# A change to a kernel

A Trainium2 kernel in Tile for eight cores. Each change is traced through the code before it is run; then its result is given, and at the end why.

## The inputs

From the reference program:

~~~python
D_MODEL = 1024
BATCH = 1
SEQ = 1024
DEPTH = 2
DIFF_HEADS = 4
DIFF_QK_DIM = 32
DIFF_V_DIM = 2 * DIFF_QK_DIM
ATTN_BLOCK = 128
DIL_HEADS = 6
DIL_HEAD_DIM = 64
DIL_PATTERNS = ((128, 1), (512, 4), (2048, 16))
DIL_BLOCK = 128
SSD_HEADS = 6
SSD_HEAD_DIM = 64
SSD_GROUPS = 2
SSD_HEADS_PER_GROUP = SSD_HEADS // SSD_GROUPS
SSD_STATE = 128
SSD_CONV = 4
SSD_CHUNK = 128
SSD_INNER = SSD_HEADS * SSD_HEAD_DIM
SSD_XBC = SSD_INNER + 2 * SSD_GROUPS * SSD_STATE
DIFF_WIDTH = DIFF_HEADS * DIFF_V_DIM
DIL_WIDTH = DIL_HEADS * DIL_HEAD_DIM
MIX_WIDTH = DIFF_WIDTH + DIL_WIDTH + SSD_INNER
IN_SIZES = (DIFF_HEADS * 2 * DIFF_QK_DIM, DIFF_HEADS * 2 * DIFF_QK_DIM, DIFF_WIDTH,
            DIL_WIDTH, DIL_WIDTH, DIL_WIDTH,
            SSD_INNER, SSD_XBC, SSD_HEADS)
IN_WIDTH = sum(IN_SIZES)
IN_OFFSETS = tuple(sum(IN_SIZES[:i + 1]) for i in range(len(IN_SIZES) - 1))
D_FF = 2816
FFN_CONV = 3
ROPE_THETA = 10000.0
NORM_EPS = 1e-6
~~~

The reference program's inputs, by name, type and shape, before any split over the cores:

~~~text
x: bfloat16 [1, 1024, 1024]
pre_mix_norm: bfloat16 [2, 1024]
w_in: bfloat16 [2, 1024, 3206]
diff_lambda: bfloat16 [2, 4, 32]
diff_head_norm: bfloat16 [2, 64]
ssd_conv_w: bfloat16 [2, 4, 896]
ssd_conv_b: bfloat16 [2, 896]
ssd_dt_bias: bfloat16 [2, 6]
ssd_A_log: bfloat16 [2, 6]
ssd_D: bfloat16 [2, 6]
ssd_norm: bfloat16 [2, 384]
w_out: bfloat16 [2, 1024, 1024]
post_mix_norm: bfloat16 [2, 1024]
pre_ffn_norm: bfloat16 [2, 1024]
ffn_up: bfloat16 [2, 1024, 5632]
ffn_conv_w: bfloat16 [2, 3, 5632]
ffn_conv_b: bfloat16 [2, 5632]
ffn_down: bfloat16 [2, 2816, 1024]
post_ffn_norm: bfloat16 [2, 1024]
~~~

## The kernel

This version passes the check below. Parts that the changes do not touch are left out, as marked.

~~~python
import math
from contextlib import ExitStack
import numpy as np
import ml_dtypes
import concourse.bass as bass
from concourse import mybir
BF = mybir.dt.bfloat16
HF = mybir.dt.float16
F32 = mybir.dt.float32
A = mybir.AluOpType
F = mybir.ActivationFunctionType
X = mybir.AxisListType.X
PSUM = bass.MemoryType.PSUM
GROUPS = [list(range(8))]
D = 1024
S = 1024
DFF = 2816
FC = 352
FT = (128, 128, 96)
NEG = -1.0e30
EPS = 1e-6
bf16 = ml_dtypes.bfloat16
DBG = None
def input_shard_spec():
    return {"x": (None, ("core_a", "core_b", "hbm"), None)}
def _tables():
# ... lines 27 to 31 left out
    for t in range(2):
# ... lines 33 to 43 left out
        perm[t, r ^ half, r] = 1.0
    def mult(dist, t):
        if t == 0:
            return (dist >= 0).astype(np.int64)
        c = ((dist <= 128).astype(np.int64) + ((dist % 4 == 0) & (dist <= 512)) + ((dist % 16 == 0) & (dist <= 2048)))
        return np.where(dist >= 0, c, 0)
# ... lines 50 to 56 left out
    fsq = np.stack([(r[:, None] <= r[None, :]), (r[:, None] > r[None, :]), np.ones((128, 128))], axis=1)
# ... lines 58 to 68 left out
def kernel(tc, ins, outs):
    nc = tc.nc
    T = {k: nc.inline_tensor(v, name=f"const_{k}") for k, v in _tables().items()}
    pid = nc.sync.partition_id()
    typ = nc.sync.snap(pid // 4)
    SYNC = mybir.DependencyInfo(mybir.DependencyClass.Sync, mybir.DependencyReason.DATA)
    NOSYNC = mybir.DependencyInfo(mybir.DependencyClass.NoSync, mybir.DependencyReason.DATA)
    def dbg(name, ap):
        if DBG is not None:
            DBG(tc, name, ap)
    def after(inst, *prev, info=SYNC):
        for p_ in prev:
            tc.add_manual_dep(inst.ins, p_.ins.name, info, reason="order")
    class Tables:
        cur = None
        load = None
        used = []
    def table(name):
        i = nc.scalar.preload_act_table_set(name)
        after(i, *Tables.used, info=NOSYNC)
        if Tables.load is not None:
            after(i, Tables.load, info=NOSYNC)
        Tables.load, Tables.used = i, []
    def act(out, in_, func, **kw):
        i = nc.scalar.activation(out, in_, func, **kw)
        if func in (F.Exp, F.Ln, F.Silu):
            after(i, Tables.load, info=NOSYNC)
            Tables.used.append(i)
        return i
    EXPSET, SILUSET = "natural_log_exp_and_others", "silu_and_others"
    with ExitStack() as es:
        cp = es.enter_context(tc.tile_pool(name="cp", bufs=1))
        wp = es.enter_context(tc.tile_pool(name="wp", bufs=1))
        hpool = es.enter_context(tc.tile_pool(name="hp", bufs=1))
        sp = es.enter_context(tc.tile_pool(name="sp", bufs=2))
        pb = es.enter_context(tc.tile_pool(name="pb", bufs=3, space=PSUM))
        ps = es.enter_context(tc.tile_pool(name="ps", bufs=2, space=PSUM))
        def big(shape=(128, 1024), dt=F32):
            return pb.tile(list(shape), dt, tag="big", name="big")
        def small(shape, dt=F32):
            return ps.tile(list(shape), dt, tag="sm", name="sm")
        def lnexp(ss, n, cols, tag):
            ln = sp.tile([128, cols], F32, name=f"ln_{tag}")
            act(ln[:], ss, F.Ln, bias=eps[:], scale=1.0 / n)
            rs = sp.tile([128, cols], F32, name=f"rs_{tag}")
            act(rs[:], ln[:], F.Exp, scale=-0.5)
            return rs
        xin = cp.tile([128, D], BF, name="xin")
        nc.sync.dma_start(out=xin[:], in_=ins["x"][0])
        grow = cp.tile([128, 128], BF, name="grow")
        nc.vector.memset(grow[:], 0.0)
        eye = cp.tile([128, 128], HF, name="eye")
        nc.scalar.dma_start(out=eye[:], in_=T["eye"][:])
        ident = eye[:]
        sq = cp.tile([128, 2, 128], BF, name="sq")
        nc.scalar.dma_start(out=sq[:], in_=T["sq"][:])
        causT, identb = (sq[:, i, :] for i in range(2))
        crow = cp.tile([128, 128], BF, name="crow")
        nc.vector.memset(crow[:], 0.0)
# ... lines 128 to 130 left out
        eps = cp.tile([128, 1], F32, name="eps")
        nc.vector.memset(eps[:], EPS)
        one = cp.tile([128, 1], F32, name="one")
# ... lines 134 to 137 left out
        gT = cp.tile([128, 32], F32, name="gT")
        nc.vector.tensor_copy(gT[:], gpt[:])
        W = [dict(), dict()]
        def load_qkv(l, which, *gate):
            if "qkv" not in W[l]:
                W[l]["qkv"] = wp.tile([128, 8, 3, 2, 64], BF, name="wqkv")
            w = W[l]["qkv"]
            src = ins["w_in"][l]
            for i, (d0, e0, e1) in enumerate(((0, 256, 64), (256, 384, 64), (512, 512, 64))):
                if i not in which:
                    continue
                offa = nc.sync.snap(pid * 64 + d0 + typ * (e0 + pid * e1))
                offb = nc.sync.snap(offa + typ * 64)
                for q, o in enumerate((offa, offb)):
                    after(nc.sync.dma_start(out=w[:, :, i, q, :], in_=src[:, bass.ds(o, 64)].rearrange("(k p) c -> p k c", p=128)), *gate)
        def load_ssd(l, *gate):
            w = wp.tile([128, 8, 1286], BF, name="wssd")
            for h in range(2):
                after(nc.sync.dma_start(out=w[:, 4 * h:4 * h + 4, :], in_=ins["w_in"][l, 512 * h:512 * h + 512, 1920:3206].rearrange("(k p) c -> p k c", p=128)), *gate)
            W[l]["ssd"] = w
        def load_out(l, *gate):
            w = wp.tile([128, 8, 1024], BF, name="wout")
            for h in range(2):
                after(nc.sync.dma_start(out=w[:, 4 * h:4 * h + 4, :], in_=ins["w_out"][l, 512 * h:512 * h + 512].rearrange("(k p) c -> p k c", p=128)), *gate)
            W[l]["out"] = w
        def load_up(l, *gate):
            w = wp.tile([128, 8, 2, FC], BF, name="wup")
            for gv in range(2):
                o = nc.sync.snap(pid * FC + gv * DFF)
                after(nc.sync.dma_start(out=w[:, :, gv, :], in_=ins["ffn_up"][l][:, bass.ds(o, FC)].rearrange("(k p) c -> p k c", p=128)), *gate)
            W[l]["up"] = w
        def load_down(l, fp, *gate):
            w = fp.tile([128, 8, 3, 1024], BF, name="wdown")
            for j in range(3):
                n = FT[j]
                after(nc.sync.dma_start(out=w[:n, :, j, :], in_=ins["ffn_down"][l].rearrange("(r c) d -> c r d", r=8)[j * 128:j * 128 + n]), *gate)
            W[l]["down"] = w
        load_qkv(0, (0, 1))
        x = cp.tile([128, D], F32, name="x")
        xb = cp.tile([128, D], BF, name="xin")
        def sumsq(src_halves, tag):
            ss = sp.tile([128, 2], F32, name=f"ss_{tag}")
            for h, s_ in enumerate(src_halves):
                jk = sp.tile([128, 512], BF, name="junk")
                nc.scalar.activation(jk[:], s_, F.Square, accum_out=ss[:, h:h + 1])
            tot = sp.tile([128, 1], F32, name=f"sst_{tag}")
            nc.vector.tensor_add(tot[:], ss[:, 0:1], ss[:, 1:2])
            return tot
        def make_h(ss, goff, xsrc):
            rs = lnexp(ss[:], D, 1, "h")
            xn = sp.tile([128, D], HF, name="xnorm", bufs=1)
            hts = []
            tiles = [hpool.tile([128, 8, 2, 128], HF, name=f"HT{i}") for i in range(4)]
            with tc.collective(replica_groups=GROUPS, shared_outs=[t[:] for t in tiles], sems=4) as cc:
                incs = []
                for h in range(2):
                    c = slice(512 * h, 512 * h + 512)
                    nc.vector.tensor_scalar(xn[:, c], xsrc[:, c], rs[:], None, op0=A.mult)
                    pt = small([128, 4, 128], HF)
                    for k in range(4):
                        nc.tensor.transpose(pt[:, k, :], xn[:, (4 * h + k) * 128:(4 * h + k + 1) * 128], ident)
                    ht = hpool.tile([128, 4, 128], HF, name=f"hT{h}")
                    nc.vector.tensor_mul(ht[:], pt[:], gT[:, goff + 4 * h:goff + 4 * h + 4].unsqueeze(2).broadcast_to([128, 4, 128]))
                    hts.append(ht)
                    for i in (2 * h, 2 * h + 1):
                        incs.append(cc.remote_dma_broadcast_einops(
                            tiles[i][:].rearrange("p r k t -> p r (k t)"),
                            ht[:, 2 * (i % 2):2 * (i % 2) + 2, :].rearrange("p k t -> p (k t)"),
                            remote_sem=cc.sems[i], repeat="R p f -> S p R f"))
                for i in range(4):
                    cc.wait_inc(cc.sems[i], incs[i], acquire=[tiles[i][:]])
                trig = cc.last_trigger
            return hts, tiles, trig
        def allgather(pool, src, n, name, dt=BF):
            t = pool.tile([128, 8, n], dt, name=name)
            with tc.collective(replica_groups=GROUPS, shared_outs=[t[:]], sems=1) as cc:
                inc = cc.remote_dma_broadcast_einops(t[:], src, remote_sem=cc.sems[0], repeat="R p f -> S p R f")
                cc.wait_inc(cc.sems[0], inc, acquire=[t[:]])
                trig = cc.last_trigger
            return t, trig
        def post_norm(pm, gain, last=False):
            ss = sumsq([pm[:, 0:512], pm[:, 512:1024]], "a")
            mg = hpool.tile([128, D], F32, name="mg")
            for h in range(2):
                c = slice(512 * h, 512 * h + 512)
                nc.vector.tensor_mul(mg[:, c], pm[:, c], gain[:, c])
            rs = lnexp(ss[:], D, 1, "p")
            for h in range(2):
                c = slice(512 * h, 512 * h + 512)
                dst = xb if last else x
                nc.vector.scalar_tensor_tensor(dst[:, c], mg[:, c], rs[:], x[:, c], op0=A.mult, op1=A.add)
            if last:
                return None
            return sumsq([x[:, 0:512], x[:, 512:1024]], "b")
        ss = sumsq([xin[:, 0:512], xin[:, 512:1024]], "b")
        H0 = make_h(ss, 0, xin)
        nc.vector.tensor_copy(x[:], xin[:])
        h0 = H0[2]
        gate0 = [h0]
        def load(dst, src, *gate):
            after(nc.sync.dma_start(out=dst, in_=src), *(gate or gate0))
        qsc = cp.tile([128, 1], F32, name="qsc")
        load(qsc[:], T["qsc"][bass.ds(typ, 1)].rearrange("o p b -> (o p) b"))
        perm = cp.tile([128, 128], HF, name="perm")
# ... lines 242 to 244 left out
        tabs = cp.tile([128, 2, S], HF, name="tabs")
        load(tabs[:], T["tabs"][bass.ds(typ, 1)].rearrange("o p a b -> (o p) a b"))
        maskq = cp.tile([128, S], F32, name="maskq")
        load(maskq[:], T["maskq"][bass.ds(typ, 1)].rearrange("o p b -> (o p) b"))
        brow = cp.tile([1, 2, 896], BF, name="brow")
        load(brow[:], ins["ssd_conv_b"][:, :].unsqueeze(0))
        sel = cp.tile([128, 80], F32, name="sel")
        load(sel[:], T["sel"][bass.ds(pid, 1)].rearrange("o b -> (o b)").partition_broadcast(128))
        fsq = cp.tile([128, 3, 128], F32, name="fsq")
        load(fsq[:], T["fsq"][:])
        ones65 = cp.tile([128, 128], HF, name="ones65")
# ... lines 256 to 258 left out
        cT = cp.tile([128, 56], F32, name="cT")
        nc.vector.tensor_copy(cT[:], cpt[:])
        def bcast(name, ap, n, dt=BF):
            t = cp.tile([128, n], dt, name=name)
            load(t[:], ap.partition_broadcast(128))
            return t
        P = [dict(), dict()]
        def load_params(l):
            p = P[l]
            p["dtb"] = bcast(f"dtb{l}", ins["ssd_dt_bias"][l], 6)
            p["al"] = bcast(f"alog{l}", ins["ssd_A_log"][l], 6)
            p["D"] = bcast(f"ssdD{l}", ins["ssd_D"][l], 6)
            p["ssdn"] = bcast(f"ssdn{l}", ins["ssd_norm"][l], 384)
            p["dh"] = bcast(f"dhn{l}", ins["diff_head_norm"][l], 64)
            p["lm"] = bcast(f"lam{l}", ins["diff_lambda"][l].rearrange("a b -> (a b)"), 128)
        def load_norms(l):
            p = P[l]
            p["pmn"] = bcast(f"pmn{l}", ins["post_mix_norm"][l], D)
            p["pfn"] = bcast(f"pfn{l}", ins["post_ffn_norm"][l], D)
            fr = p["fr"] = cp.tile([4, 2, FC], BF, name=f"frow{l}")
            for gv in range(2):
                o = nc.sync.snap(pid * FC + gv * DFF)
                load(fr[0:3, gv, :], ins["ffn_conv_w"][l][:, bass.ds(o, FC)])
                load(fr[3:4, gv, :], ins["ffn_conv_b"][l:l + 1, bass.ds(o, FC)])
        def derive_A(l):
            p = P[l]
            ea = cp.tile([128, 6], F32, name=f"ea{l}")
            act(ea[:], p["al"][:], F.Exp)
            p["A"] = cp.tile([128, 6], F32, name=f"A{l}")
            nc.vector.tensor_scalar_mul(p["A"][:], ea[:], -1.0)
        def derive(l):
            p = P[l]
            li = 0.8 - 0.6 * math.exp(-0.3 * l)
            lp = cp.tile([128, 2, 32], F32, name=f"lp{l}")
            lv = p["lm"][:].rearrange("p (a b c) -> p a b c", a=2, b=2)
            nc.vector.tensor_mul(lp[:], lv[:, :, 0, :], lv[:, :, 1, :])
            ls = cp.tile([128, 2], F32, name=f"ls{l}")
            nc.vector.reduce_sum(ls[:], lp[:], axis=X)
            le = cp.tile([128, 2], F32, name=f"le{l}")
            act(le[:], ls[:], F.Exp)
            p["nlam"] = cp.tile([128, 1], F32, name=f"nlam{l}")
            nc.vector.scalar_tensor_tensor(p["nlam"][:], le[:, 0:1], -1.0, le[:, 1:2], op0=A.mult, op1=A.add)
            nc.vector.tensor_scalar_add(p["nlam"][:], p["nlam"][:], -li)
            p["dhn"] = cp.tile([128, 64], F32, name=f"dhg{l}")
            nc.vector.tensor_scalar_mul(p["dhn"][:], p["dh"][:], 1.0 - li)
            fr = p["fr"]
            pt = small([128, 6, 4], BF)
            t = cp.tile([128, 6, 4], F32, name=f"fT{l}")
            for gv in range(2):
                for j in range(3):
                    n = FT[j]
                    nc.tensor.transpose(pt[:n, 3 * gv + j, :], fr[:, gv, 128 * j:128 * j + n], identb[0:4, 0:4])
            nc.vector.tensor_copy(t[:, 0:6:3, :], pt[:, 0:6:3, :])
            nc.vector.tensor_copy(t[:, 1:6:3, :], pt[:, 1:6:3, :])
            nc.vector.tensor_copy(t[:96, 2:6:3, :], pt[:96, 2:6:3, :])
            p["fT"] = t
        diags = [None, None]
        def make_diags(l, *gate):
            dg = cp.tile([128, 4, 7, 128], HF, name="cdiag")
            for m in range(7):
                w4 = cT[:, 28 * l + m:28 * l + 28:7]
                i_ = nc.gpsimd.tensor_mul(dg[:, :, m, :], ident.unsqueeze(1).broadcast_to([128, 4, 128]), w4.unsqueeze(2).broadcast_to([128, 4, 128]))
                after(i_, *gate, info=NOSYNC)
            diags[l] = dg
        make_diags(0)
        load_params(0)
        global_pool = []
        for l in range(2):
            p, w = P[l], W[l]
            if l == 0:
                hts, HT, trig_h = H0
            else:
                hts, HT, trig_h = make_h(ss, 8, x)
            table(SILUSET)
            mxs = ExitStack()
            mp = mxs.enter_context(tc.tile_pool(name=f"mx{l}", bufs=1, reuse_waits="tile"))
            order = tc.manual_schedule(engines={mybir.EngineType.PE, mybir.EngineType.Activation, mybir.EngineType.DVE})
            order.__enter__()
            wq, wssd = w["qkv"], w["ssd"]
            raw_ = mp.tile([128, 2, S], HF, name="PT", bufs=2)
            raw = [raw_[:, i, :] for i in range(2)]
            qk = [mp.tile([128, S], HF, name=f"qk{i}") for i in range(2)]
            QT, KT = qk
            pqk = []
            mneg = mp.tile([128, 8, 2], F32, name="mneg")
            den = mp.tile([128, 8, 2], F32, name="den")
            osrc = mp.tile([128, 8, 128], HF, name="osrc")
            V = mp.tile([128, 8, 128], HF, name="V")
            def proj_qk(c):
                pq = big((128, 2, 512))
                for k in range(8):
                    for i in range(2):
                        nc.tensor.matmul(pq[:, i, :], lhsT=wq[:, k, i].rearrange("p a b -> p (a b)"), rhs=HT[k // 2][:, 4 * c:4 * c + 4, k % 2, :], start=(k == 0), stop=(k == 7), skip_group_check=True)
                pqk.append(pq)
                cs = slice(512 * c, 512 * c + 512)
                nc.scalar.activation(raw[0][:, cs], pq[:, 0, :], F.Copy, scale=qsc[:])
                nc.scalar.activation(raw[1][:, cs], pq[:, 1, :], F.Copy)
            def rope(c):
                cs = slice(512 * c, 512 * c + 512)
                for i in range(2):
                    pw = small([128, 512])
                    nc.tensor.matmul(pw[:], lhsT=perm[:], rhs=raw[i][:, cs], start=True, stop=True)
                    t1 = mp.tile([128, 512], HF, name="ropet1", bufs=2)
                    nc.vector.tensor_mul(t1[:], raw[i][:, cs], tabs[:, 0, cs])
                    t2 = mp.tile([128, 512], HF, name="ropet2", bufs=2)
                    nc.vector.tensor_mul(t2[:], pw[:], tabs[:, 1, cs])
                    nc.vector.tensor_add(qk[i][:, cs], t1[:], t2[:])
            pvs = []
            def proj_v(c):
                if c == 0:
                    pvs.append(big((128, 8, 128)))
                pv = pvs[0]
                for t in range(4 * c, 4 * c + 4):
                    for k in range(8):
                        nc.tensor.matmul(pv[:, t, :], lhsT=HT[k // 2][:, t, k % 2, :], rhs=wq[:, k, 2].rearrange("p a b -> p (a b)"), start=(k == 0), stop=(k == 7))
                nc.scalar.activation(V[:, 4 * c:4 * c + 4, :], pv[:, 4 * c:4 * c + 4, :], F.Copy)
            Pq, PTs, Sc = {}, {}, {}
            def score(qb):
                n = (qb + 1) * 128
                if n <= 512:
                    b = big((128, 2, 512))
                    pss = [b[:, 0, :], b[:, 1, :]]
                else:
                    pss = [big()[:, :], big()[:, :]]
                for k0 in range(0, n, 512):
                    kn = min(512, n - k0)
                    for a in range(2):
                        nc.tensor.matmul(pss[a][:, k0:k0 + kn], lhsT=QT[64 * a:64 * a + 64, qb * 128:qb * 128 + 128], rhs=KT[64 * a:64 * a + 64, k0:k0 + kn], start=True, stop=True)
                sc = Sc[qb] = mp.tile([128, 2, S], F32, name="sc", bufs=2)
                for a in range(2):
                    nc.vector.tensor_tensor_reduce(out=sc[:, a, :n], in0=pss[a][:, :n], in1=maskq[:, (7 - qb) * 128:], scale=-1.0, scalar=-NEG, op0=A.add, op1=A.min, accum_out=mneg[:, qb, a:a + 1])
            def expo(qb):
                n = (qb + 1) * 128
                sc = Sc.pop(qb)
                pq = Pq[qb] = mp.tile([128, 2, S], HF, name="pq", bufs=3)
                for a in range(2):
                    act(pq[:, a, :n], sc[:, a, :n], F.Exp, scale=-1.0, bias=mneg[:, qb, a:a + 1], accum_out=den[:, qb, a:a + 1])
            def trans(qb):
                pq = Pq.pop(qb)
                nb = qb + 1
                pt = big((128, 2, 8, 128), HF)
                PT = PTs[qb] = mp.tile([128, 2, 8, 128], HF, name="PT", bufs=2)
                for a in range(2):
                    for kb in range(nb):
                        nc.tensor.transpose(pt[:, a, kb, :], pq[:, a, kb * 128:kb * 128 + 128], ident)
                if qb < 2:
                    nc.scalar.activation(PT[:, :, :nb, :], pt[:, :, :nb, :], F.Copy)
                else:
                    nc.scalar.activation(PT[:, 0, :nb, :], pt[:, 0, :nb, :], F.Copy)
                    nc.vector.tensor_copy(PT[:, 1, :nb, :], pt[:, 1, :nb, :])
            def av(qb):
                PT = PTs.pop(qb)
                rd = sp.tile([128, 2, 1], F32, name="rden")
                nc.vector.reciprocal(rd[:], den[:, qb, :].unsqueeze(2))
                po = small([128, 2, 64])
                for a in range(2):
                    for kb in range(qb + 1):
                        nc.tensor.matmul(po[:, a, :], lhsT=PT[:, a, kb, :], rhs=V[:, kb, 64 * a:64 * a + 64], start=(kb == 0), stop=(kb == qb))
                nc.vector.tensor_mul(osrc[:, qb, :].rearrange("p (a d) -> p a d", a=2), po[:], rd[:].broadcast_to([128, 2, 64]))
            def mt(shape, dt_, name):
                return mp.tile(list(shape), dt_, name=name)
            xs = mt([128, 7, 132], HF, "xs")
            siz = mt([128, 384], F32, "siz")
            dtx = mt([128, 6], F32, "dtx")
            cvs = mt([128, 7, 128], HF, "cvs")
            xn = mt([128, 5, 128], HF, "xn")
            xh = xn[:, 0:3, :].rearrange("p a (b c) -> p (a b) c", b=2)
            dt, a_, nab, edt, ldt, tot_ = (mt([128, 6], F32, n_) for n_ in ("dt", "a_", "nab", "edt", "ldt", "tot"))
            ag = mt([128, 6, 128], F32, "ag")
            eac = mt([128, 12], F32, "eac")
            st8 = mt([128, 396], BF, "st8")
            xdt = mt([128, 6, 64], HF, "xdt")
            yd = mt([128, 6, 64], F32, "yd")
            G = mt([128, 6, 128], BF, "G")
            R = {}
            def ssd_proj():
                px = big((128, 8, 128))
                for m in range(7):
                    for k in range(8):
                        nc.tensor.matmul(px[:, m, :], lhsT=wssd[:, k, 384 + m * 128:384 + (m + 1) * 128], rhs=hts[k // 4][:, k % 4, :], start=(k == 0), stop=(k == 7))
                hs = mt([128, 7, 3], HF, "hs")
                nc.vector.tensor_copy(hs[:], px[:, 0:7, 125:128])
                nc.scalar.activation(xs[:, :, 3:131], px[:, 0:7, :], F.Copy)
                R["halo"], _ = allgather(mp, hs[:].rearrange("p a b -> p (a b)"), 21, "halo", HF)
                pz = small([128, 390])
                for k in range(8):
                    nc.tensor.matmul(pz[:, 0:384], lhsT=hts[k // 4][:, k % 4, :], rhs=wssd[:, k, 0:384], start=(k == 0), stop=(k == 7))
                for k in range(8):
                    nc.tensor.matmul(pz[:, 384:390], lhsT=hts[k // 4][:, k % 4, :], rhs=wssd[:, k, 1280:1286], start=(k == 0), stop=(k == 7))
                act(siz[:], pz[:, 0:384], F.Silu)
                nc.vector.tensor_add(dtx[:], pz[:, 384:390], p["dtb"][:])
                nc.vector.scalar_tensor_tensor(nab[:], dtx[:], -1.0, dtx[:], op0=A.mult, op1=A.min)
            def ssd_halo():
                hpd = mt([128, 21, 8], F32, "hpd")
                nc.vector.tensor_mul(hpd[:], R["halo"][:].rearrange("p r f -> p f r"), sel[:, 72:80].unsqueeze(1).broadcast_to([128, 21, 8]))
                with nc.allow_low_precision("one nonzero term"):
                    nc.vector.reduce_sum(xs[:, :, 0:3], hpd[:].rearrange("p (a b) r -> p a b r", a=7), axis=X)
            def ssd_conv():
                pcv = big((128, 8, 128))
                for m in range(7):
                    nc.tensor.matmul(pcv[:, m, :], lhsT=brow[:, l, 128 * m:128 * m + 128], rhs=ones65[0:1, :], start=True, stop=False)
                    for j in range(4):
                        nc.tensor.matmul(pcv[:, m, :], lhsT=diags[l][:, j, m, :], rhs=xs[:, m, j:j + 128], start=False, stop=(j == 3))
                act(cvs[:], pcv[:, 0:7, :], F.Silu)
                table(EXPSET)
                derive_A(l)
                act(edt[:], nab[:], F.Exp)
                act(ldt[:], edt[:], F.Ln, bias=one[:])
            def ssd_dt():
                nc.vector.scalar_tensor_tensor(dt[:], dtx[:], 0.0, ldt[:], op0=A.max, op1=A.add)
                nc.vector.tensor_mul(a_[:], dt[:], p["A"][:])
                nc.gpsimd.tensor_mul(ag[:], fsq[:, 1:2, :].broadcast_to([128, 6, 128]), a_[:].unsqueeze(2).broadcast_to([128, 6, 128]))
            def ssd_tok():
                ptn = small([128, 5, 128], HF)
                for m in range(5):
                    nc.tensor.transpose(ptn[:, m, :], cvs[:, m, :], ident)
                nc.vector.tensor_copy(xn[:], ptn[:])
                pc = small([128, 18])
                for i in range(3):
                    nc.tensor.matmul(pc[:, 6 * i:6 * i + 6], lhsT=fsq[:, i, :], rhs=a_[:], start=True, stop=True)
                act(eac[:], pc[:, 0:12], F.Exp)
                nc.vector.tensor_copy(tot_[:], pc[:, 12:18])
                nc.vector.tensor_copy(st8[:, 384:390], tot_[:])
                nc.vector.tensor_sub(st8[:, 390:396], tot_[:], st8[:, 384:390])
                nc.vector.tensor_mul(xdt[:], xh, dt[:].unsqueeze(2).broadcast_to([128, 6, 64]))
            def ssd_xdd():
                xdd = R["xdd"] = mt([128, 6, 64], BF, "xdd")
                nc.vector.tensor_mul(xdd[:], xdt[:], eac[:, 6:12].unsqueeze(2).broadcast_to([128, 6, 64]))
            def ssd_state():
                xdd = R["xdd"]
                pst = small([128, 2, 192])
                for g in range(2):
                    nc.tensor.matmul(pst[:, g, :], lhsT=xn[:, 3 + g, :], rhs=xdd[:, 3 * g:3 * g + 3, :].rearrange("p a b -> p (a b)"), start=True, stop=True)
                nc.scalar.activation(st8[:, 0:384], pst[:].rearrange("p a b -> p (a b)"), F.Copy)
                R["sta"], R["trig"] = allgather(mp, st8[:], 396, "sta")
            def ssd_cb():
                pcb = small([128, 2, 128])
                for g in range(2):
                    nc.tensor.matmul(pcb[:, g, :], lhsT=cvs[:, 3 + g, :], rhs=cvs[:, 5 + g, :], start=True, stop=True)
                cbm = R["cbm"] = mt([128, 2, 128], BF, "cbm")
                nc.vector.tensor_mul(cbm[:], pcb[:], causT.unsqueeze(1).broadcast_to([128, 2, 128]))
            def ssd_decay():
                pl = big((128, 8, 128))
                for h in range(6):
                    nc.tensor.matmul(pl[:, h, :], lhsT=ag[:, h, :], rhs=fsq[:, 0, :], start=True, stop=True)
                E = mt([128, 6, 128], BF, "E")
                act(E[:], pl[:, 0:6, :], F.Exp)
                cbm = R["cbm"]
                for g in range(2):
                    nc.gpsimd.tensor_mul(G[:, 3 * g:3 * g + 3, :], E[:, 3 * g:3 * g + 3, :], cbm[:, g:g + 1, :].broadcast_to([128, 3, 128]))
                nc.gpsimd.tensor_mul(yd[:], xh, p["D"][:].unsqueeze(2).broadcast_to([128, 6, 64]))
            def ssd_yd():
                pyd = small([128, 6, 64])
                for h in range(6):
                    nc.tensor.matmul(pyd[:, h, :], lhsT=G[:, h, :], rhs=xdt[:, h, :], start=True, stop=True)
                nc.vector.tensor_add(yd[:], yd[:], pyd[:])
            def ssd_weights():
                sta = R["sta"]
                tt = mt([128, 8, 6], F32, "tt")
                nc.vector.tensor_add(tt[:], sta[:, :, 384:390], sta[:, :, 390:396])
                wt = mt([128, 8, 6, 8], F32, "E")
                nc.vector.tensor_mul(wt[:], tt[:].rearrange("p j h -> p h j").unsqueeze(1).broadcast_to([128, 8, 6, 8]), sel[:, 0:64].rearrange("p (c j) -> p c j", c=8).unsqueeze(2).broadcast_to([128, 8, 6, 8]))
                ws = mt([128, 8, 6], F32, "ws")
                nc.vector.reduce_sum(ws[:], wt[:], axis=X)
                we = R["we"] = mt([128, 8, 6], F32, "we")
                act(we[:], ws[:], F.Exp)
            def ssd_prev():
                global_pool.clear()
                sta, we = R["sta"], R["we"]
                nc.vector.tensor_mul(we[:], we[:], sel[:, 64:72].unsqueeze(2).broadcast_to([128, 8, 6]))
                pr = R["pr"] = sta[:, :, 0:384].rearrange("p c (a b) -> p c a b", a=6)
                for c in (0, 4, 1, 5, 2, 6, 3, 7):
                    eng = nc.vector if c >= 5 else nc.gpsimd
                    i_ = eng.tensor_mul(pr[:, c], pr[:, c], we[:, c, :].unsqueeze(2).broadcast_to([128, 6, 64]))
                    if c < 5:
                        global_pool.append(i_)
            def ssd_out1():
                pr = R["pr"]
                ppv = small([128, 384])
                for n_, c in enumerate((5, 6, 7, 0, 4, 1, 2, 3)):
                    nc.tensor.matmul(ppv[:], lhsT=identb, rhs=pr[:, c].rearrange("p a b -> p (a b)"), start=(n_ == 0), stop=(n_ == 7))
                prev = R["prev"] = mt([128, 384], BF, "prev")
                nc.scalar.activation(prev[:], ppv[:], F.Copy)
            def ssd_out2():
                prev = R["prev"]
                pyo = small([128, 6, 64])
                for g in range(2):
                    nc.tensor.matmul(pyo[:, 3 * g:3 * g + 3, :].rearrange("p a b -> p (a b)"), lhsT=cvs[:, 5 + g, :], rhs=prev[:, 192 * g:192 * g + 192], start=True, stop=True)
                y = mt([128, 6, 64], F32, "y")
                nc.vector.tensor_mul(y[:], pyo[:], eac[:, 0:6].unsqueeze(2).broadcast_to([128, 6, 64]))
                nc.vector.tensor_add(y[:], y[:], yd[:])
                yf = R["yf"] = y[:].rearrange("p a b -> p (a b)")
                nc.vector.tensor_mul(yf, yf, siz[:])
                ssg = mt([128, 2], F32, "ssg")
                for g in range(2):
                    jk = sp.tile([128, 512], BF, name="junk")
                    nc.scalar.activation(jk[:, :192], yf[:, 192 * g:192 * g + 192], F.Square, accum_out=ssg[:, g:g + 1])
                R["rsg"] = lnexp(ssg[:], 192, 2, "g")
            osd = mt([128, 384], HF, "osd")
            def ssd_out3():
                yf, rsg = R["yf"], R["rsg"]
                for g in range(2):
                    gs = slice(192 * g, 192 * g + 192)
                    nc.vector.scalar_tensor_tensor(osd[:, gs], yf[:, gs], rsg[:, g:g + 1], p["ssdn"][:, gs], op0=A.mult, op1=A.mult)
                dbg(f"osd{l}", osd[:])
            if l == 0:
                proj_qk(0)
                proj_qk(1)
                proj_v(0)
                proj_v(1)
                ssd_proj()
                rope(0)
                rope(1)
                ssd_halo()
                score(7)
                ssd_conv()
            else:
                ssd_proj()
                proj_qk(0)
                ssd_halo()
                proj_qk(1)
                rope(0)
                ssd_conv()
                rope(1)
                proj_v(0)
                proj_v(1)
                score(7)
            ssd_dt()
            expo(7)
            ssd_tok()
            ssd_xdd()
            score(6)
            ssd_state()
            if l == 0:
                gate0[0] = R["trig"]
# ... lines 594 to 597 left out
            if l == 0:
                load_norms(1)
            trans(7)
            expo(6)
            ssd_cb()
            score(5)
            ssd_decay()
            av(7)
            trans(6)
            expo(5)
            score(4)
            av(6)
            ssd_yd()
            trans(5)
            expo(4)
            score(3)
            ssd_weights()
            av(5)
            trans(4)
            expo(3)
            ssd_prev()
            score(2)
            av(4)
            trans(3)
            expo(2)
            score(1)
            score(0)
            expo(1)
            expo(0)
            ssd_out1()
            av(3)
            trans(2)
            ssd_out2()
            trans(1)
            av(2)
            ssd_out3()
            trans(0)
            av(1)
            av(0)
            dbg(f"osrc{l}", osrc[:].rearrange("p a b -> p (a b)"))
            og = mp.tile([128, 8, 128], HF, name="og")
            with tc.collective(replica_groups=GROUPS, shared_outs=[og[:]], sems=1) as cc:
                inc = cc.remote_dma_broadcast_einops(og[:], osrc[:], remote_sem=cc.sems[0], rearrange="R P S F -> S P R F")
                cc.wait_inc(cc.sems[0], inc, acquire=[og[:]])
            derive(l)
            order.__exit__(None, None, None)
            od = mp.tile([128, 4, 64], F32, name="od")
            nc.vector.scalar_tensor_tensor(od[:], og[:, 0:4, 64:128], p["nlam"][:], og[:, 0:4, 0:64], op0=A.mult, op1=A.add)
            oq = mp.tile([128, 4, 64], F32, name="oq")
            nc.vector.tensor_mul(oq[:], od[:], od[:])
            sso = mp.tile([128, 4], F32, name="sso")
            nc.vector.reduce_sum(sso[:], oq[:], axis=X)
            rso = lnexp(sso[:], 64, 4, "o")
            nc.vector.tensor_mul(od[:], od[:], rso[:].unsqueeze(2).broadcast_to([128, 4, 64]))
            odb = mp.tile([128, 4, 64], HF, name="odb")
            nc.vector.tensor_mul(odb[:], od[:], p["dhn"][:].unsqueeze(1).broadcast_to([128, 4, 64]))
            dbg(f"od{l}", odb[:].rearrange("p a b -> p (a b)"))
            odf = odb[:].rearrange("p a b -> p (a b)")
            srcs = [osd[:, 0:128], osd[:, 128:256], osd[:, 256:384], og[:, 4, :], og[:, 5, :], og[:, 6, :], odf[:, 0:128], odf[:, 128:256]]
            kidx = [5, 6, 7, 2, 3, 4, 0, 1]
            mT = mp.tile([128, 8, 128], HF, name="V")
            for a0, a1 in ((0, 3), (3, 6), (6, 8)):
                pt = small([128, 4, 128], HF)
                for i in range(a0, a1):
                    nc.tensor.transpose(pt[:, i - a0, :], srcs[i], ident)
                nc.vector.tensor_copy(mT[:, a0:a1, :], pt[:, 0:a1 - a0, :])
            pmx = big()
            for i, c in [(i, c) for i in range(6) for c in range(2)] + [(i, c) for c in range(2) for i in (6, 7)]:
                    nc.tensor.matmul(pmx[:, 512 * c:512 * c + 512], lhsT=mT[:, i, :], rhs=w["out"][:, kidx[i], 512 * c:512 * c + 512], start=(i == 0), stop=(i == 7), skip_group_check=True)
            mxs.close()
            ss = post_norm(pmx, p["pmn"])
            dbg(f"x{l}", x[:])
            hts, HT, trig_f = make_h(ss, 16 + 8 * l, x)
            table(SILUSET)
            if l == 0:
                make_diags(1, global_pool[-1])
            ffs = ExitStack()
            fp = ffs.enter_context(tc.tile_pool(name=f"ff{l}", bufs=1, reuse_waits="tile"))
            load_down(l, fp, trig_f)
            wup, wd, fT = w["up"], w["down"], p["fT"]
            aTs = [fp.tile([128, 8, 128], BF, name=f"aT{j}") for j in range(3)]
            pu = {}
            order = [(0, 0), (1, 0), (0, 1), (1, 1), (0, 2), (1, 2)]
            with tc.collective(replica_groups=GROUPS, shared_outs=[t[:] for t in aTs], sems=3) as cc:
                def conv(gv, j):
                    n = FT[j]
                    u = pu.pop((gv, j))
                    f_ = fT[:n, 3 * gv + j, :]
                    acc = fp.tile([128, S], F32, name="acc", bufs=3)
                    nc.scalar.activation(acc[:n, :], u[:n, :], F.Identity, scale=f_[:, 2:3], bias=f_[:, 3:4])
                    nc.vector.scalar_tensor_tensor(acc[:n, 1:], u[:n, :S - 1], f_[:, 1:2], acc[:n, 1:], op0=A.mult, op1=A.add)
                    nc.vector.scalar_tensor_tensor(acc[:n, 2:], u[:n, :S - 2], f_[:, 0:1], acc[:n, 2:], op0=A.mult, op1=A.add)
                    return acc
                def mmul(gv, j, k):
                    n = FT[j]
                    for c in range(2):
                        nc.tensor.matmul(pu[(gv, j)][:n, 512 * c:512 * c + 512], lhsT=wup[:, k, gv, 128 * j:128 * j + n], rhs=HT[k // 2][:, 4 * c:4 * c + 4, k % 2, :], start=(k == 0), stop=(k == 7), skip_group_check=True)
# ... lines 695 to 701 left out
                for i, (gv, j) in enumerate(order):
# ... lines 703 to 708 left out
                    if gv == 0:
                        sg = fp.tile([128, S], BF, name="sg", bufs=2)
                        act(sg[:n, :], acc[:n, :], F.Silu)
                        sgs[j] = sg
                    else:
                        at = fp.tile([128, 8, 128], BF, name=f"at{j}")
                        nc.vector.tensor_mul(at[:n].rearrange("p a b -> p (a b)"), sgs[j][:n, :], acc[:n, :])
                        incs.append(cc.remote_dma_broadcast_einops(aTs[j][:n], at[:n], remote_sem=cc.sems[j], rearrange="R P S F -> S P R F"))
                table(EXPSET)
                for j in range(3):
                    cc.wait_inc(cc.sems[j], incs[j], acquire=[aTs[j][:]])
                trig_a = cc.last_trigger
            if l == 0:
                load_ssd(1, trig_a)
                load_qkv(1, (0, 1, 2), trig_a)
            pd = big()
            for j in range(3):
                n = FT[j]
                for r, c in ([(r, c) for r in range(8) for c in range(2)] if j < 2 else [(r, c) for c in range(2) for r in range(8)]):
                        nc.tensor.matmul(pd[:, 512 * c:512 * c + 512], lhsT=aTs[j][:n, r, :], rhs=wd[:n, r, j, 512 * c:512 * c + 512], start=(j == 0 and r == 0), stop=(j == 2 and r == 7), skip_group_check=True)
            ffs.close()
            ss = post_norm(pd, p["pfn"], last=(l == 1))
            dbg(f"xf{l}", x[:])
        outg = [hpool.tile([128, 8, 256], BF, name=f"HT{i}") for i in range(4)]
        with tc.collective(replica_groups=GROUPS, shared_outs=[t[:] for t in outg], sems=4) as cc:
            incs = []
            for i in range(4):
                incs.append(cc.remote_dma_broadcast_einops(outg[i][:], xb[:, 256 * i:256 * i + 256], remote_sem=cc.sems[i], repeat="R p f -> S p R f"))
            for i in range(4):
                cc.wait_inc(cc.sems[i], incs[i], acquire=[outg[i][:]])
# ... lines 739 to 741 left out
~~~

## The check

Each version is built for the chip and then run in the instruction-level simulator with its race detector on. The run must end, and the outputs must be finite and agree with the reference within bounds. A version can fail by a data race, a semaphore race, a deadlock, NaN or inf, wrong values, a read of memory that it has not written, or a refusal by the build. The simulator fills memory that was never written with NaN and refuses most reads of bytes that still belong to an earlier tile. Tile gives a tile its slot at its first write; tiles of one tag take their slots in the order in which the code first writes them, while other ready work may be reordered; a deadlock over slots is found when the kernel is built.

## Change 1, to the kernel above

~~~diff
--- before.py
+++ after.py
@@ -101,12 +101,21 @@
         wp = es.enter_context(tc.tile_pool(name="wp", bufs=1))
         hpool = es.enter_context(tc.tile_pool(name="hp", bufs=1))
         sp = es.enter_context(tc.tile_pool(name="sp", bufs=2))
-        pb = es.enter_context(tc.tile_pool(name="pb", bufs=3, space=PSUM))
-        ps = es.enter_context(tc.tile_pool(name="ps", bufs=2, space=PSUM))
+        psum = {}
+        nphase = [0]
+        def phase(nb):
+            if "st" in psum:
+                psum["st"].close()
+            st = psum["st"] = ExitStack()
+            i_ = nphase[0]
+            nphase[0] += 1
+            psum["b"] = st.enter_context(tc.tile_pool(name=f"pb{i_}", bufs=nb, space=PSUM, reuse_waits="tile"))
+            psum["s"] = st.enter_context(tc.tile_pool(name=f"ps{i_}", bufs=8 - 2 * nb, space=PSUM, reuse_waits="tile"))
+        phase(2)
         def big(shape=(128, 1024), dt=F32):
-            return pb.tile(list(shape), dt, tag="big", name="big")
+            return psum["b"].tile(list(shape), dt, tag="big", name="big")
         def small(shape, dt=F32):
-            return ps.tile(list(shape), dt, tag="sm", name="sm")
+            return psum["s"].tile(list(shape), dt, tag="sm", name="sm")
         def lnexp(ss, n, cols, tag):
             ln = sp.tile([128, cols], F32, name=f"ln_{tag}")
             act(ln[:], ss, F.Ln, bias=eps[:], scale=1.0 / n)
@@ -216,19 +225,29 @@
                 trig = cc.last_trigger
             return t, trig
         def post_norm(pm, gain, last=False):
-            ss = sumsq([pm[:, 0:512], pm[:, 512:1024]], "a")
+            ss = sp.tile([128, 2], F32, name="ss_a")
             mg = hpool.tile([128, D], F32, name="mg")
             for h in range(2):
                 c = slice(512 * h, 512 * h + 512)
+                jk = sp.tile([128, 512], BF, name="junk")
+                nc.scalar.activation(jk[:], pm[:, c], F.Square, accum_out=ss[:, h:h + 1])
                 nc.vector.tensor_mul(mg[:, c], pm[:, c], gain[:, c])
-            rs = lnexp(ss[:], D, 1, "p")
+            tot = sp.tile([128, 1], F32, name="sst_a")
+            nc.vector.tensor_add(tot[:], ss[:, 0:1], ss[:, 1:2])
+            rs = lnexp(tot[:], D, 1, "p")
+            ss = sp.tile([128, 2], F32, name="ss_b")
             for h in range(2):
                 c = slice(512 * h, 512 * h + 512)
                 dst = xb if last else x
                 nc.vector.scalar_tensor_tensor(dst[:, c], mg[:, c], rs[:], x[:, c], op0=A.mult, op1=A.add)
+                if not last:
+                    jk = sp.tile([128, 512], BF, name="junk")
+                    nc.scalar.activation(jk[:], x[:, c], F.Square, accum_out=ss[:, h:h + 1])
             if last:
                 return None
-            return sumsq([x[:, 0:512], x[:, 512:1024]], "b")
+            tot = sp.tile([128, 1], F32, name="sst_b")
+            nc.vector.tensor_add(tot[:], ss[:, 0:1], ss[:, 1:2])
+            return tot
         ss = sumsq([xin[:, 0:512], xin[:, 512:1024]], "b")
         H0 = make_h(ss, 0, xin)
         nc.vector.tensor_copy(x[:], xin[:])
@@ -335,8 +354,7 @@
             order = tc.manual_schedule(engines={mybir.EngineType.PE, mybir.EngineType.Activation, mybir.EngineType.DVE})
             order.__enter__()
             wq, wssd = w["qkv"], w["ssd"]
-            raw_ = mp.tile([128, 2, S], HF, name="PT", bufs=2)
-            raw = [raw_[:, i, :] for i in range(2)]
+            raw = [mp.tile([128, S], HF, name=f"PT{i}", bufs=2)[:] for i in range(2)]
             qk = [mp.tile([128, S], HF, name=f"qk{i}") for i in range(2)]
             QT, KT = qk
             pqk = []
@@ -396,16 +414,26 @@
             def trans(qb):
                 pq = Pq.pop(qb)
                 nb = qb + 1
-                pt = big((128, 2, 8, 128), HF)
-                PT = PTs[qb] = mp.tile([128, 2, 8, 128], HF, name="PT", bufs=2)
+                PTs[qb] = []
+                if qb < 4:
+                    pt = small([128, 2, nb, 128], HF)
+                    PT = mp.tile([128, 2, nb, 128], HF, name="PT1", bufs=2)
+                    for a in range(2):
+                        for kb in range(nb):
+                            nc.tensor.transpose(pt[:, a, kb, :], pq[:, a, kb * 128:kb * 128 + 128], ident)
+                        PTs[qb].append(PT[:, a])
+                    nc.scalar.activation(PT[:], pt[:], F.Copy)
+                    return
                 for a in range(2):
+                    pt = small([128, nb, 128], HF)
+                    PT = mp.tile([128, nb, 128], HF, name=f"PT{a}", bufs=2)
                     for kb in range(nb):
-                        nc.tensor.transpose(pt[:, a, kb, :], pq[:, a, kb * 128:kb * 128 + 128], ident)
-                if qb < 2:
-                    nc.scalar.activation(PT[:, :, :nb, :], pt[:, :, :nb, :], F.Copy)
-                else:
-                    nc.scalar.activation(PT[:, 0, :nb, :], pt[:, 0, :nb, :], F.Copy)
-                    nc.vector.tensor_copy(PT[:, 1, :nb, :], pt[:, 1, :nb, :])
+                        nc.tensor.transpose(pt[:, kb, :], pq[:, a, kb * 128:kb * 128 + 128], ident)
+                    if a == 0:
+                        nc.scalar.activation(PT[:], pt[:], F.Copy)
+                    else:
+                        nc.vector.tensor_copy(PT[:], pt[:])
+                    PTs[qb].append(PT[:])
             def av(qb):
                 PT = PTs.pop(qb)
                 rd = sp.tile([128, 2, 1], F32, name="rden")
@@ -413,7 +441,7 @@
                 po = small([128, 2, 64])
                 for a in range(2):
                     for kb in range(qb + 1):
-                        nc.tensor.matmul(po[:, a, :], lhsT=PT[:, a, kb, :], rhs=V[:, kb, 64 * a:64 * a + 64], start=(kb == 0), stop=(kb == qb))
+                        nc.tensor.matmul(po[:, a, :], lhsT=PT[a][:, kb, :], rhs=V[:, kb, 64 * a:64 * a + 64], start=(kb == 0), stop=(kb == qb))
                 nc.vector.tensor_mul(osrc[:, qb, :].rearrange("p (a d) -> p a d", a=2), po[:], rd[:].broadcast_to([128, 2, 64]))
             def mt(shape, dt_, name):
                 return mp.tile(list(shape), dt_, name=name)
@@ -424,7 +452,7 @@
             xn = mt([128, 5, 128], HF, "xn")
             xh = xn[:, 0:3, :].rearrange("p a (b c) -> p (a b) c", b=2)
             dt, a_, nab, edt, ldt, tot_ = (mt([128, 6], F32, n_) for n_ in ("dt", "a_", "nab", "edt", "ldt", "tot"))
-            ag = mt([128, 6, 128], F32, "ag")
+            ag = mt([128, 6, 128], HF, "ag")
             eac = mt([128, 12], F32, "eac")
             st8 = mt([128, 396], BF, "st8")
             xdt = mt([128, 6, 64], HF, "xdt")
@@ -500,7 +528,7 @@
             def ssd_decay():
                 pl = big((128, 8, 128))
                 for h in range(6):
-                    nc.tensor.matmul(pl[:, h, :], lhsT=ag[:, h, :], rhs=fsq[:, 0, :], start=True, stop=True)
+                    nc.tensor.matmul(pl[:, h, :], lhsT=ag[:, h, :], rhs=causT, start=True, stop=True)
                 E = mt([128, 6, 128], BF, "E")
                 act(E[:], pl[:, 0:6, :], F.Exp)
                 cbm = R["cbm"]
@@ -570,24 +598,25 @@
                 rope(0)
                 rope(1)
                 ssd_halo()
+                ssd_conv()
+                ssd_dt()
                 score(7)
-                ssd_conv()
             else:
                 ssd_proj()
                 proj_qk(0)
+                proj_qk(1)
                 ssd_halo()
-                proj_qk(1)
                 rope(0)
+                proj_v(0)
+                rope(1)
                 ssd_conv()
-                rope(1)
-                proj_v(0)
+                ssd_dt()
+                score(7)
                 proj_v(1)
-                score(7)
-            ssd_dt()
+            ssd_tok()
             expo(7)
-            ssd_tok()
+            score(6)
             ssd_xdd()
-            score(6)
             ssd_state()
             if l == 0:
                 gate0[0] = R["trig"]
@@ -599,39 +628,39 @@
                 load_norms(1)
             trans(7)
             expo(6)
+            score(5)
             ssd_cb()
-            score(5)
             ssd_decay()
+            expo(5)
+            trans(6)
             av(7)
-            trans(6)
-            expo(5)
             score(4)
+            expo(4)
+            trans(5)
             av(6)
+            score(3)
+            expo(3)
             ssd_yd()
-            trans(5)
-            expo(4)
-            score(3)
             ssd_weights()
+            trans(4)
             av(5)
-            trans(4)
-            expo(3)
             ssd_prev()
             score(2)
-            av(4)
-            trans(3)
-            expo(2)
             score(1)
             score(0)
+            expo(2)
+            trans(3)
+            av(4)
+            ssd_out1()
             expo(1)
             expo(0)
-            ssd_out1()
-            av(3)
             trans(2)
             ssd_out2()
+            av(3)
             trans(1)
+            trans(0)
+            ssd_out3()
             av(2)
-            ssd_out3()
-            trans(0)
             av(1)
             av(0)
             dbg(f"osrc{l}", osrc[:].rearrange("p a b -> p (a b)"))
@@ -640,33 +669,46 @@
                 inc = cc.remote_dma_broadcast_einops(og[:], osrc[:], remote_sem=cc.sems[0], rearrange="R P S F -> S P R F")
                 cc.wait_inc(cc.sems[0], inc, acquire=[og[:]])
             derive(l)
-            order.__exit__(None, None, None)
             od = mp.tile([128, 4, 64], F32, name="od")
-            nc.vector.scalar_tensor_tensor(od[:], og[:, 0:4, 64:128], p["nlam"][:], og[:, 0:4, 0:64], op0=A.mult, op1=A.add)
             oq = mp.tile([128, 4, 64], F32, name="oq")
-            nc.vector.tensor_mul(oq[:], od[:], od[:])
             sso = mp.tile([128, 4], F32, name="sso")
-            nc.vector.reduce_sum(sso[:], oq[:], axis=X)
-            rso = lnexp(sso[:], 64, 4, "o")
-            nc.vector.tensor_mul(od[:], od[:], rso[:].unsqueeze(2).broadcast_to([128, 4, 64]))
             odb = mp.tile([128, 4, 64], HF, name="odb")
-            nc.vector.tensor_mul(odb[:], od[:], p["dhn"][:].unsqueeze(1).broadcast_to([128, 4, 64]))
-            dbg(f"od{l}", odb[:].rearrange("p a b -> p (a b)"))
             odf = odb[:].rearrange("p a b -> p (a b)")
             srcs = [osd[:, 0:128], osd[:, 128:256], osd[:, 256:384], og[:, 4, :], og[:, 5, :], og[:, 6, :], odf[:, 0:128], odf[:, 128:256]]
             kidx = [5, 6, 7, 2, 3, 4, 0, 1]
-            mT = mp.tile([128, 8, 128], HF, name="V")
-            for a0, a1 in ((0, 3), (3, 6), (6, 8)):
+            mT = [mp.tile([128, n_, 128], HF, name=f"mT{i_}") for i_, n_ in enumerate((3, 3, 2))]
+            pmx = big()
+            def tr(a0, a1, g):
                 pt = small([128, 4, 128], HF)
                 for i in range(a0, a1):
                     nc.tensor.transpose(pt[:, i - a0, :], srcs[i], ident)
-                nc.vector.tensor_copy(mT[:, a0:a1, :], pt[:, 0:a1 - a0, :])
-            pmx = big()
-            for i, c in [(i, c) for i in range(6) for c in range(2)] + [(i, c) for c in range(2) for i in (6, 7)]:
-                    nc.tensor.matmul(pmx[:, 512 * c:512 * c + 512], lhsT=mT[:, i, :], rhs=w["out"][:, kidx[i], 512 * c:512 * c + 512], start=(i == 0), stop=(i == 7), skip_group_check=True)
+                nc.vector.tensor_copy(mT[g][:], pt[:, 0:a1 - a0, :])
+            def om(i, c):
+                nc.tensor.matmul(pmx[:, 512 * c:512 * c + 512], lhsT=mT[i // 3][:, i % 3, :], rhs=w["out"][:, kidx[i], 512 * c:512 * c + 512], start=(i == 0), stop=(i == 7), skip_group_check=True)
+            tr(0, 3, 0)
+            for i in range(3):
+                om(i, 0)
+                om(i, 1)
+            nc.vector.scalar_tensor_tensor(od[:], og[:, 0:4, 64:128], p["nlam"][:], og[:, 0:4, 0:64], op0=A.mult, op1=A.add)
+            nc.vector.tensor_mul(oq[:], od[:], od[:])
+            nc.vector.reduce_sum(sso[:], oq[:], axis=X)
+            rso = lnexp(sso[:], 64, 4, "o")
+            tr(3, 6, 1)
+            for i in range(3, 6):
+                om(i, 0)
+                om(i, 1)
+            for h in range(4):
+                nc.vector.scalar_tensor_tensor(odb[:, h, :], od[:, h, :], rso[:, h:h + 1], p["dhn"][:], op0=A.mult, op1=A.mult)
+            dbg(f"od{l}", odb[:].rearrange("p a b -> p (a b)"))
+            tr(6, 8, 2)
+            for c in range(2):
+                om(6, c)
+                om(7, c)
             mxs.close()
             ss = post_norm(pmx, p["pmn"])
+            order.__exit__(None, None, None)
             dbg(f"x{l}", x[:])
+            phase(3)
             hts, HT, trig_f = make_h(ss, 16 + 8 * l, x)
             table(SILUSET)
             if l == 0:
@@ -728,7 +770,10 @@
                         nc.tensor.matmul(pd[:, 512 * c:512 * c + 512], lhsT=aTs[j][:n, r, :], rhs=wd[:n, r, j, 512 * c:512 * c + 512], start=(j == 0 and r == 0), stop=(j == 2 and r == 7), skip_group_check=True)
             ffs.close()
             ss = post_norm(pd, p["pfn"], last=(l == 1))
+            if l == 0:
+                phase(2)
             dbg(f"xf{l}", x[:])
+        psum["st"].close()
         outg = [hpool.tile([128, 8, 256], BF, name=f"HT{i}") for i in range(4)]
         with tc.collective(replica_groups=GROUPS, shared_outs=[t[:] for t in outg], sems=4) as cc:
             incs = []
~~~

### Trace

1. Hunks in order.
 - Pools: `pb`/`ps` become per-phase PSUM pools. `phase(nb)` gives `big` nb slots and `small` 8 - 2*nb.
 - `post_norm`: the square sums are interleaved per half.
 - `raw`: two tiles under tags `PT0` and `PT1`.
 - `trans`/`av`: transposes go through `small`; PT is split per head, or joint under `PT1` when qb < 4.
 - `ag` becomes HF, and the `ssd_decay` rhs becomes `causT`.
 - Schedules of both layers' openings and of the shared attention part are reordered.
 - Tail: `mT` is split in three, matmuls are interleaved, and `order.__exit__` moves after `post_norm`.
 - Phase switches: `phase(3)` before the FFN, `phase(2)` after layer 0, and a close at the end.

2. PSUM space. A `big` is 1024 * 4 = 4096 bytes, two banks. `phase(2)`: 2 * 2 + 4 = 8 banks. `phase(3)`: 3 * 2 + 2 = 8 banks. Each partition has 8 banks, so both phases fit exactly, provided the old pool is closed first, which `psum["st"].close()` does. In the mixer, however, `big` drops from three slots to two. Every place that keeps a `big` live across other `big` calls therefore has to be counted.

3. `post_norm`. `ss[:, h:h+1]` is written for h = 0 and 1 by the `accum_out` of the squares, before `tensor_add` reads both. `tot` then feeds `lnexp`. In the second part each half of `x` is written by `scalar_tensor_tensor` and then read by Square over the same `c`. For `last`, Square is skipped and None returned. The name `ss` is rebound only after `tot` has been taken. This hunk holds.

4. `trans` shapes. For qb = 7, `[128, 8, 128]` HF is 2048 bytes, one bank. For qb = 3, `[128, 2, 4, 128]` HF is 2048 bytes, also one bank. For qb = 0 it is 512 bytes. The copies cover exactly what was transposed. `av` reads `PT[a][:, kb, :]`; `PTs[qb]` holds two entries on either path, since the early return follows two appends. The readers are ScalarE and VectorE, which may read PSUM.

5. Could the PT slots deadlock near the end? Tag `PT1`, two slots: `trans(3)` and `trans(2)` hold both, `av(3)` frees one, `trans(1)` takes it, and `trans(0)` needs the slot of `trans(2)`. The first write of that tile is the ACT copy, which waits for `av(2)`. On PE, `av(2)` comes after the transposes of `trans(0)`, but those write only `pt`, and `av(2)` does not need the copy of block 0. Its reciprocal on DVE follows `ssd_out3`, whose `rsg` comes from ACT work issued before `trans(0)`. ACT waits and PE proceeds, so no cycle forms.

6. `sc`, two slots: `score(2)`, `score(1)`, `score(0)` now come in a row. The third `sc` waits on DVE for `expo(2)` on ACT. `expo(2)` needs only the results of `score(2)` and a `pq` slot; `pq` has three, and those of blocks 5, 4 and 3 are in use. Block 2 takes the slot of block 5, freed by `trans(5)`, long past. No cycle here either.

7. `ag` and `causT`. `ag` is written by GpSimd from SBUF into SBUF, which is legal. `causT` is `sq[:, 0, :]`, BF, loaded at the start. Its contents come from `_tables`, partly left out; use as the causal mask in `ssd_cb` and the first plane of `fsq` both point to the r <= c triangle. Rounding `ag` to fp16 costs about 2^-11 relative per term, then sums accumulate in fp32. A mix of two 16-bit formats also occurs in the `brow`/`ones65` matmul.

8. Layer 0 opening, `big` by `big`: pq0, pq1, pv (slot of pq0), px (slot of pq1), pcv (slot of pv), then the two tiles of `score(7)`. `proj_v(0)` and `proj_v(1)` are adjacent, so pv is finished and copied by ACT before px and pcv need slots. `pcv` is read by `act(cvs...)`, px by the copies into `hs` and `xs`. Both slots are free before `score(7)` without needing anything after it. Layer 0 passes this point.

9. Layer 1 opening, from `phase(2)` again, two slots, in code order:
 - `ssd_proj`: px in slot 0.
 - `proj_qk(0)`: pq0 in slot 1.
 - `proj_qk(1)`: pq1 in slot 0, after the copies of px.
 - `proj_v(0)`: `pvs.append(big((128, 8, 128)))`, pv in slot 1, after the copies of pq0. It writes t = 0..3 only.
 - `ssd_conv`: pcv in slot 0, after the copies of pq1.
 - `score(7)`, then `proj_v(1)`.

 Is pv still live at `score(7)`? `proj_v(1)` takes `pv = pvs[0]` and writes `pv[:, t, :]` for t = 4..7, then reads `pv[:, 4:8, :]` on ACT. These are accesses of the same tile, so its release depends on them. Slot 1 stays held.

10. `score(7)`: n = 8 * 128 = 1024 > 512, so `pss = [big()[:, :], big()[:, :]]`, two tiles. The first trip k0 = 0, a = 0 writes pss[0], which takes slot 0 once `act(cvs...)` has read pcv. The trip k0 = 0, a = 1 writes pss[1] and needs another slot. Slot 0 belongs to pss[0]: the trip k0 = 512, a = 0 has yet to write it and the DVE reduction has yet to read it, and both follow the blocked matmul. Slot 1 belongs to pv, released only after the matmuls of `proj_v(1)`.

11. Can PE run `proj_v(1)` before the blocked matmul? The region is under `tc.manual_schedule(engines={PE, Activation, DVE})`, entered before these calls and now left only after `post_norm`. PE keeps the written order, and there `proj_v(1)` follows `score(7)`. So pss[1] waits for pv's release, and the release waits for PE instructions behind pss[1]. That closes a cycle, with no semaphore timing involved. The removed order had `proj_v(1)` before `score(7)` and three slots.

12. Remaining tail. `mT[g]` is written by `tr` before `om` reads `mT[i // 3][:, i % 3]`; i = 6, 7 give group 2, indices 0, 1, within its shape. `pmx` starts at i = 0 and stops at i = 7 in each half. `rso` is written before the `odb` loop. Nothing fails there.

13. Weighing. The one fault found is the slot cycle in layer 1: two `big` slots, pv half filled, and a `score(7)` that needs two. It holds on every schedule that respects the PE order, and a cycle over slots is found while building, before any value is computed. The only doubt is whether the manual schedule might move `proj_v(1)` forward. The forecast is a deadlock.

Verdict before the run: it deadlocks (chance of passing: 4 in 100).

### Result

The version deadlocked.

~~~text
concourse.bass_interp.DeadlockException: Deadlock detected!
Tile big_1666 (needed by I-1668, InstMatmult from kernel.py::404) is waiting for a slot of tag 'big' (without tag= or offset=, a tile's tag is its name) of pool 'pb2' (bufs=2); all of that tag's slots are held by big_1570, big_1665.
If the tiles on a line above must be live at the same time, raise bufs= for their tag or give some of them another tag.
Core 0, ins I-1669, InstMatmult from kernel.py::404 deadlocked waiting for instruction I-1668, InstMatmult from kernel.py::404 to start in instruction I-1669
Core 0, ins I-1670, InstMatmult from kernel.py::404 deadlocked waiting for instruction I-1669, InstMatmult from kernel.py::404 to start in instruction I-1670
Core 0, ins I-1672, InstCustomDveAnt from kernel.py::407 deadlocked waiting for instruction I-1669, InstMatmult from kernel.py::404 to complete in instruction I-1672
Core 0, ins I-1673, InstCustomDveAnt from kernel.py::407 deadlocked waiting for instruction I-1668, InstMatmult from kernel.py::404 to complete in instruction I-1673
Core 0, ins I-1673, InstCustomDveAnt from kernel.py::407 deadlocked waiting for instruction I-1672, InstCustomDveAnt from kernel.py::407 to start in instruction I-1673
Core 0, ins I-1674, InstMatmult from kernel.py::391 deadlocked waiting for instruction I-1670, InstMatmult from kernel.py::404 to start in instruction I-1674
Core 0, ins I-1675, InstMatmult from kernel.py::391 deadlocked waiting for instruction I-1674, InstMatmult from kernel.py::391 to start in instruction I-1675
Core 0, ins I-1676, InstMatmult from kernel.py::391 deadlocked waiting for instruction I-1675,
~~~

## Trying a fix

Steps 9 to 11 found this fault. `big_1666` is `pss[1]`, `big_1665` is `pss[0]` and `big_1570` is `pv`, in `pb2` with `bufs=2`. I-1668 is the blocked score matmul at line 404; I-1674 at line 391 is `proj_v(1)`, queued behind it. The message is cut afterwards.

~~~diff
--- before.py
+++ after.py
@@ -612,6 +612,6 @@
                 ssd_conv()
                 ssd_dt()
+                proj_v(1)
                 score(7)
-                proj_v(1)
             ssd_tok()
             expo(7)
~~~

With `proj_v(1)` first, `pv` gets its last writes and its ScalarE copy before `score(7)`, and `pcv` is read by `act(cvs...)`, so both `big` slots come free without later work. No tile or byte is added. Later `score` calls need at most two slots, each freed by its own reduction, and `trans` uses `small`. Left are faults hidden so far: the fp16 `ag`, the pool switches and the reordered tail. These count as small risks. Chance of passing: 87 in 100.

The patched version passed the check.

The run confirms that the slot cycle is gone and that no second fault showed behind it in the check; the patched version was not run on a chip. The patch cures the fault: `pv` is filled and copied before `score(7)` takes both slots. It gives up the change's issue of `score(7)` ahead of `proj_v(1)` on TensorE in layer 1. Layer 0 already had the safe order. The fp16 `ag` and the pool switches passed along with it, but no run tested either alone.

## Why change 1 failed

A tile keeps its slot until its last access, and PE keeps the written order under `tc.manual_schedule`. The first rule is shown by the message together with the code, the second by the code's `engines=` set and the queue of waiting instructions. A tile half filled by PE therefore holds its slot across all PE work written between its two halves. Before the change, `bufs=3` left two slots beside `pv`, and `proj_v(1)` stood before `score(7)`; either one kept these lines from closing the cycle.

On a chip. The build stops while the instructions are being ordered, so no program exists and nothing reaches a chip.

The trace in hindsight. The forecast was right, by the right cause. Steps 9 to 11 decided it, and they hold.

Step 6 is false in "those of blocks 5, 4 and 3 are in use": `trans(5)` and `trans(4)` come before `expo(2)`, so only block 3 still waits to be read. Its conclusion stands.

Step 7 rests partly on the left-out contents of `causT`. The patched version keeps the `ag`, PT and `sc` changes and passed, which settles for the check the doubts of steps 5 to 7, though no run tested these hunks one by one. The trace named no second fault, and none showed.

To carry over. When a change cuts the slots of a tag or reorders calls under a manual schedule, count for each layer which tiles are still waiting for later writes or reads when a call needs new slots. Under a manual schedule, a tile shared by two calls holds its slot across everything placed between them on a listed engine that both calls use.
